# A change to a kernel

A Trainium2 kernel in Tile for eight cores. Each change is traced through the code before it is run; then its result is given, and at the end why.

## The inputs

From the reference program:

~~~python
D_MODEL = 1024
BATCH = 1
SEQ = 512
DEPTH = 1
CHUNK = 64
MIX_WIDTH = D_MODEL
CONV_W = MIX_WIDTH // 2
LRU_W = MIX_WIDTH - CONV_W
N_CONV_HEADS = 8
N_LRU_HEADS = 8
CONV_HD = CONV_W // N_CONV_HEADS
LRU_HD = LRU_W // N_LRU_HEADS
SHORT_CONV_K = 3
LRU_CONV_K = 4
LRU_C = 8.0
N_IN = 3 * CONV_W + 2 * LRU_W
PEER_HEADS = 8
PEER_TOPK = 16
N_KEYS = 128
N_EXPERTS = N_KEYS * N_KEYS
PEER_DK = 128
PEER_DK_HALF = PEER_DK // 2
PEER_BLOCK = 128
EPS = 1e-6
kernel_name = "hybrid_conv_rglru_peer_adaln_block"
_drawn_inputs = setup_float32
def setup_float32(seed: int = 0) -> dict:
    key = jax.random.key(0)
    ks = jax.random.split(key, 24)
    f32 = jnp.float32
    L = DEPTH
    def nrm(k, shape, scale):
        return jax.random.normal(k, shape, f32) * scale
    a8 = jax.random.uniform(ks[13], (L, N_LRU_HEADS, LRU_HD), f32, 0.9, 0.999)
    a_base = a8 ** (1.0 / LRU_C)
    lru_lambda = jnp.log(a_base) - jnp.log1p(-a_base)
    return {
        "x": nrm(ks[0], (BATCH, SEQ, D_MODEL), 1.0),
        "c": nrm(ks[1], (BATCH, D_MODEL), 1.0),
        "w_ada": nrm(ks[2], (L, D_MODEL, 6 * D_MODEL), 0.5 * D_MODEL ** -0.5),
        "b_ada": nrm(ks[3], (L, 6 * D_MODEL), 0.02),
        "norm1_g": 1.0 + nrm(ks[4], (L, D_MODEL), 0.02),
        "w_in": nrm(ks[5], (L, D_MODEL, N_IN), D_MODEL ** -0.5),
        "conv_a_w": nrm(ks[6], (L, SHORT_CONV_K, CONV_W), SHORT_CONV_K ** -0.5),
        "conv_b_w": nrm(ks[7], (L, LRU_CONV_K, LRU_W), LRU_CONV_K ** -0.5),
        "conv_b_b": nrm(ks[8], (L, LRU_W), 0.02),
        "w_r": nrm(ks[9], (L, N_LRU_HEADS, LRU_HD, LRU_HD), LRU_HD ** -0.5),
        "b_r": nrm(ks[10], (L, N_LRU_HEADS, LRU_HD), 0.02),
        "w_i": nrm(ks[11], (L, N_LRU_HEADS, LRU_HD, LRU_HD), LRU_HD ** -0.5),
        "b_i": nrm(ks[12], (L, N_LRU_HEADS, LRU_HD), 0.02),
        "lru_lambda": lru_lambda,
        "gn_a": 1.0 + nrm(ks[14], (L, CONV_W), 0.02),
        "gn_b": 1.0 + nrm(ks[15], (L, LRU_W), 0.02),
        "w_out": nrm(ks[16], (L, MIX_WIDTH, D_MODEL), MIX_WIDTH ** -0.5),
        "norm2_g": 1.0 + nrm(ks[17], (L, D_MODEL), 0.02),
        "w_q": nrm(ks[18], (L, D_MODEL, PEER_HEADS * PEER_DK), D_MODEL ** -0.5),
        "sub_keys": nrm(ks[19], (L, PEER_HEADS, 2, N_KEYS, PEER_DK_HALF), PEER_DK_HALF ** -0.5),
        "expert_u": nrm(ks[20], (L, N_EXPERTS, D_MODEL), D_MODEL ** -0.5),
        "expert_v": nrm(ks[21], (L, N_EXPERTS, D_MODEL), PEER_HEADS ** -0.5),
        "final_g": 1.0 + nrm(ks[22], (D_MODEL,), 0.02),
    }
def setup_float32(seed=0):
    import zlib
    import numpy as np
    out = dict(_drawn_inputs(seed))
    spreads = {}
    factors = {'norm1_g': 5.495,
     'conv_b_b': 3.281,
     'b_r': 53.912,
     'b_i': 48.931,
     'gn_a': 22.112,
     'gn_b': 53.321,
     'norm2_g': 29.417,
     'final_g': 22.299}
    for name, (base, spread) in spreads.items():
        noise = np.random.default_rng([zlib.crc32(name.encode()), seed]).standard_normal(out[name].shape)
        drawn = base * np.exp(spread * noise) if base else spread * noise
        out[name] = __import__('jax').numpy.asarray(drawn.astype(out[name].dtype))
    for name, factor in factors.items():
        out[name] = (out[name] * factor).astype(out[name].dtype)
    return out
def setup_inputs():
    return {k: jnp.asarray(v).astype(jnp.bfloat16) for k, v in setup_float32(0).items()}
~~~

## The kernel

This version passes the check below. Parts that the changes do not touch are left out, as marked.

~~~python
from concourse import mybir
import concourse.bass as bass
from concourse.masks import make_identity
ALL = ("core_a", "core_b", "hbm")
GROUPS = [list(range(8))]
BF = mybir.dt.bfloat16
HF = mybir.dt.float16
F32 = mybir.dt.float32
I32 = mybir.dt.int32
ACT = mybir.ActivationFunctionType
OP = mybir.AluOpType
AX = mybir.AxisListType
EPS = 1e-6
NEG = -3.0e38
def input_shard_spec():
    return {
        "w_ada": (None, None, ALL),
        "b_ada": (None, ALL),
        "conv_a_w": (None, None, ALL),
        "conv_b_w": (None, None, ALL),
        "conv_b_b": (None, ALL),
        "w_r": (None, ALL, None, None),
# ... lines 23 to 29 left out
def kernel(tc, ins, outs):
    nc = tc.nc
    V, S, T, G = nc.vector, nc.scalar, nc.tensor, nc.gpsimd
    def coll(dst, src, stream=None, **kw):
        with tc.collective(replica_groups=GROUPS, shared_outs=[dst], sems=1, stream=stream) as cc:
            (r,) = cc.sems
            inc = cc.remote_dma_broadcast_einops(dst, src, remote_sem=r, **kw)
            cc.wait_inc(r, inc, acquire=[dst])
    pid = nc.sync.partition_id()
    with tc.sbuf_pool(name="const", bufs=1) as cp, \
# ... lines 40 to 42 left out
        def pa(shape, dt):
            return pp.tile(shape, dt, tag="a", bufs=2, name="psa")
        def pb(shape, dt):
            return pp.tile(shape, dt, tag="b", bufs=2, name="psb")
        def pc(shape, dt):
            return pp.tile(shape, dt, tag="c", bufs=4, name="psc")
        def pu2(shape, dt):
            return pp.tile(shape, dt, tag="u", bufs=2, name="psu")
        idf = cp.tile([128, 128], F32, name="idf")
        make_identity(nc, idf[:])
        with tc.sbuf_pool(name="front", bufs=1) as fp:
            crow = fp.tile([9, 128], BF, name="crow")
            V.memset(crow[:], 0.0)
            nc.scalar.dma_start(out=crow[8:9, 64:128], in_=ins["lru_lambda"][0, :, :])
            nc.scalar.dma_start(out=crow[0:8, :], in_=ins["c"][0, :].rearrange("(k p) -> k p", p=128))
            rowsA = fp.tile([32, 128], BF, name="rowsA")
            V.memset(rowsA[:], 0.0)
            rowsB = fp.tile([16, 128], BF, name="rowsB")
            wri = fp.tile([128, 2, 64], BF, name="wri")
            cbr = fp.tile([128, 64], BF, name="cbr")
            fgrow = cp.tile([8, 128], BF, name="fgrow")
            sq, gq = nc.scalar, nc.gpsimd
            sq.dma_start(out=rowsA[0:6, :], in_=ins["b_ada"][0, :].rearrange("(k p) -> k p", p=128))
            sq.dma_start(out=rowsA[6:14, :], in_=ins["norm1_g"][0, :].rearrange("(k p) -> k p", p=128))
            gq.dma_start(out=rowsA[15:16, 64:128], in_=ins["b_r"][0, :, :])
            gq.dma_start(out=rowsA[16:17, 64:128], in_=ins["b_i"][0, :, :])
            gq.dma_start(out=rowsA[18:21, 0:64], in_=ins["conv_a_w"][0, :, :])
            gq.dma_start(out=rowsA[17:21, 64:128], in_=ins["conv_b_w"][0, :, :])
            gq.dma_start(out=rowsA[21:22, 64:128], in_=ins["conv_b_b"][:, :])
            gq.dma_start(out=wri[64:128, 0, :], in_=ins["w_r"][0, 0, :, :])
            gq.dma_start(out=wri[64:128, 1, :], in_=ins["w_i"][0, 0, :, :])
            gq.dma_start(out=cbr[64:65, :], in_=ins["conv_b_b"][:, :])
            gq.dma_start(out=rowsB[0:8, :], in_=ins["norm2_g"][0, :].rearrange("(k p) -> k p", p=128))
            gq.dma_start(out=rowsB[8:16, 0:64], in_=ins["gn_a"][0, :].rearrange("(k p) -> k p", p=64))
            gq.dma_start(out=rowsB[8:16, 64:128], in_=ins["gn_b"][0, :].rearrange("(k p) -> k p", p=64))
            gq.dma_start(out=fgrow[:], in_=ins["final_g"][:].rearrange("(k p) -> k p", p=128))
            queue = []
            def depend(late, early):
                tc.add_manual_dep(late.ins, early.ins.name,
                                  mybir.DependencyInfo(mybir.DependencyClass.Sync, mybir.DependencyReason.DATA), reason="throttle")
            def bulk(out, in_, window=5):
                d = nc.sync.dma_start(out=out, in_=in_)
                if len(queue) >= window:
                    tc.add_manual_dep(d.ins, queue[-window].ins.name,
                                      mybir.DependencyInfo(mybir.DependencyClass.Sync, mybir.DependencyReason.DATA), reason="throttle")
                queue.append(d)
                return d
            xt = fp.tile([128, 4, 1024], BF, name="xt")
            def loadx(lo):
                for tt in (lo, lo + 1):
                    bulk(xt[:, tt, :], ins["x"][0, tt * 128:(tt + 1) * 128, :])
            wada = wp.tile([128, 8, 768], BF, tag="w16", bufs=2, name="wada")
            for k in range(8):
                bulk(wada[:, k, :], ins["w_ada"][0, k * 128:(k + 1) * 128, :])
            win = fp.tile([128, 8, 5, 64], BF, name="win")
            secs = (1, 3, 2, 4, 0)
            def loadw(slot):
                bulk(win[:, :, slot, :], ins["w_in"][0, :, bass.ds(pid * 64 + secs[slot] * 512, 64)].rearrange("(k p) c -> p k c", p=128))
            loadx(0)
            for slot in (1, 0, 3, 2):
                loadw(slot)
            loadx(2)
            def uvtile(nm):
                return wp.tile([128, 1024], BF, tag="uv", bufs=16, name=nm)
            us = []
            xown = fp.tile([128, 2, 256], BF, name="xown")
            def loadu(n, win_=5):
                for i in range(len(us), n):
                    u = uvtile("u")
                    bulk(u[:], ins["expert_u"][0, i * 128:(i + 1) * 128, :], win_)
                    us.append(u)
            loadw(4)
            loadu(8)
            wout = wp.tile([128, 8, 1024], BF, tag="w16", bufs=2, name="wout")
            for hf in range(2):
                for q in range(4):
                    bulk(wout[hf * 64:(hf + 1) * 64, q * 2:(q + 1) * 2, :],
                         ins["w_out"][0, hf * 512 + q * 128:hf * 512 + (q + 1) * 128, :].rearrange("(r c) f -> c r f", c=64))
            keys = fp.tile([128, 4, 2, 2, 64], BF, name="keys")
            wq = wp.tile([128, 8, 1024], BF, tag="w16", bufs=2, name="wq")
            def loadug(lo, hi, gate):
                for i in range(lo, hi):
                    u = uvtile("u")
                    depend(bulk(u[:], ins["expert_u"][0, i * 128:(i + 1) * 128, :], 3), gate)
                    us.append(u)
            def loadwq(lo, hi, gate):
                for k in range(lo, hi):
                    d = bulk(wq[:, k, :], ins["w_q"][0, k * 128:(k + 1) * 128, :], 3)
                    depend(d, gate)
            if True:
                for hh in range(2):
                    for c in range(2):
                        d = bulk(keys[:, :, c, hh, :], ins["sub_keys"][0, hh * 4:(hh + 1) * 4, c, :, :].rearrange("h n d -> n h d"), 3)
            idh = cp.tile([128, 128], HF, name="idh")
            idb = cp.tile([128, 128], BF, name="idb")
            epst = cp.tile([128, 1], F32, name="epst")
            V.memset(epst[:], EPS)
            dum = cp.tile([128, 1], F32, name="dum")
            def preload(fn):
                S.activation(dum[:], epst[:], fn)
            preload(ACT.Tanh)
            ones = cp.tile([128, 256], BF, name="ones")
            V.memset(ones[:], 1.0)
            cin = fp.tile([128, 515], HF, name="cin")
            L = slice(64, 128)
            C = slice(0, 64)
            V.memset(cin[L, 0:3], 0.0)
            cina = fp.tile([128, 514], F32, name="cina")
            V.memset(cina[C, 0:2], 0.0)
            V.tensor_copy(idb[:], idf[:])
            V.tensor_copy(idh[:], idf[:])
            def warm(n):
                pw = pc([128, 256], F32)
                for _ in range(n):
                    T.matmul(pw[:], ones[:, 0:128], ones[:], start=True, stop=True)
            cT = pa([128, 10], BF)
            T.transpose(cT[:, 0:9], crow[:], idb[0:9, 0:9])
            ch = fp.tile([128, 8], F32, name="ch")
            V.tensor_scalar(ch[:], cT[:, 0:8], 0.5, None, OP.mult)
            cth = fp.tile([128, 8], F32, name="cth")
            S.activation(cth[:], cT[:, 0:8], ACT.Tanh, scale=0.5)
            lam = fp.tile([128, 1], F32, name="lam")[L, :]
            V.tensor_copy(lam, cT[L, 8:9])
            sm = fp.tile([128, 10], F32, name="sm")
            V.tensor_scalar(sm[L, 0:1], lam, -1.0, None, OP.mult)
            V.tensor_tensor(sm[L, 1:2], sm[L, 0:1], lam, OP.max)
            cact = fp.tile([128, 8], HF, name="cact")
# ... lines 170 to 174 left out
            mhalf = cp.tile([128, 1], F32, name="mhalf")
            V.memset(mhalf[:], -0.5)
            rT = pa([128, 32], BF)
            T.transpose(rT[:], rowsA[:], idb[0:32, 0:32])
            par = cp.tile([128, 32], F32, name="par")
# ... lines 180 to 186 left out
            sp, sn = sm[L, 8:9], sm[L, 9:10]
            V.tensor_copy(par[:], rT[:])
            cbh = fp.tile([128, 1], BF, name="cbh")
            V.tensor_copy(cbh[L, :], par[L, 21:22])
            hbp = pa([128, 2], F32)
            for w in range(2):
                T.matmul(hbp[L, w:w + 1], wri[L, w, :], cbh[L, :], start=True, stop=True)
            hb = fp.tile([128, 2], F32, name="hb")
            V.tensor_tensor(hb[L, :], hbp[L, :], par[L, 15:17], OP.add)
            V.tensor_scalar(hb[L, :], hb[L, :], 0.5, None, OP.mult)
            wg = fp.tile([128, 4, 2, 64], HF, name="wg")
            dg = fp.tile([128, 4, 64], HF, name="dg")
            da = fp.tile([128, 3, 64], F32, name="da")
            for t in range(4):
                V.tensor_scalar(wg[L, t, :, :], wri[L, :, :], par[L, 17 + t:18 + t], None, OP.mult)
                G.tensor_scalar(dg[L, t, :], idf[L, 64:128], par[L, 17 + t:18 + t], None, OP.mult)
                if t:
                    G.tensor_scalar(da[C, t - 1, :], idf[C, 0:64], par[C, 17 + t:18 + t], None, OP.mult)
            ss = fp.tile([128, 4], F32, name="ss")
            xn = fp.tile([128, 4, 1024], HF, name="xn")
            rs = fp.tile([128, 4], F32, name="rs")
            xnT = fp.tile([128, 8, 512], HF, name="xnT")
            def xsq(tt, eng):
                junk = fp.tile([128, 1024], BF, tag="junk", bufs=2, name="junk")
                if eng is S:
                    S.activation(junk[:], xt[:, tt, :], ACT.Square, accum_out=ss[:, tt:tt + 1])
                else:
                    V.scalar_tensor_tensor(junk[:], xt[:, tt, :], 1.0, xt[:, tt, :], OP.mult, OP.mult, accum_out=ss[:, tt:tt + 1])
            def xscale(tt, r):
                V.tensor_scalar(xn[:, tt, :], xt[:, tt, :], r, None, OP.mult)
            def xtr(tt):
                pt = pc([128, 8, 128], HF)
                for dt in range(8):
                    T.transpose(pt[:, dt, :], xn[:, tt, dt * 128:(dt + 1) * 128], idh[:])
                return pt
            def xev(tt, pt, eng):
                if eng is S:
                    S.activation(xnT[:, :, tt * 128:(tt + 1) * 128], pt[:], ACT.Copy)
                else:
                    V.tensor_copy(xnT[:, :, tt * 128:(tt + 1) * 128], pt[:])
            xsq(0, S)
            ps = pa([128, 6], F32)
            for j in range(6):
                for k in range(8):
                    T.matmul(ps[:, j:j + 1], wada[:, k, j * 128:(j + 1) * 128], cact[:, k:k + 1], start=(k == 0), stop=(k == 7))
            adaown = fp.tile([128, 6], F32, name="adaown")
            V.tensor_tensor(adaown[:], ps[:], par[:, 0:6], OP.add)
            ada = cp.tile([128, 8, 6], F32, name="ada")
            coll(ada[:], adaown[:], repeat="R p f -> S p R f")
            warm(8)
            xsq(1, V)
            S.activation(rs[:, 0:2], ss[:, 0:2], ACT.Sqrt, scale=1.0 / 1024, bias=epst[:])
            preload(ACT.Tanh)
            V.reciprocal(rs[:, 0:2], rs[:, 0:2])
            xscale(0, rs[:, 0:1])
            xscale(1, rs[:, 1:2])
            pt0 = xtr(0)
            pt1 = xtr(1)
            xev(0, pt0, V)
            xev(1, pt1, S)
            adaf = ada[:].rearrange("p r f -> p (r f)")
            sh1, sc1, g1c, sh2, sc2, g2c = (adaf[:, 8 * s:8 * s + 8] for s in range(6))
            UT = wp.tile([128, 8, 2048], BF, name="UT")
            ucount = [0]
            pend = []
            def ut(tag=None):
                i = ucount[0]
                ucount[0] += 1
                pt = (pc if tag == "c" else pu2)([128, 8, 128], BF)
                for dt in range(8):
                    T.transpose(pt[:, dt, :], us[i][:, dt * 128:(dt + 1) * 128], idb[:])
                pend.append((i, pt))
            def uc(eng):
                i, pt = pend.pop(0)
                if eng is S:
                    S.activation(UT[:, :, i * 128:(i + 1) * 128], pt[:], ACT.Copy)
                else:
                    V.tensor_copy(UT[:, :, i * 128:(i + 1) * 128], pt[:])
            def rsqrt(nm, src, scale, n):
                w = fp.tile([128, 2, n], F32, tag="rw" + nm, bufs=1, name="rw" + nm)
                V.tensor_scalar(w[:, 0, :], src, scale, EPS, OP.mult, OP.add)
                G.tensor_tensor(w[:, 1, :], w[:, 0, :], mhalf[:].to_broadcast([128, n]), OP.pow)
                return w[:, 1, :]
            A1 = cp.tile([128, 8], F32, name="A1")
            V.scalar_tensor_tensor(A1[:], sc1, 1.0, par[:, 6:14], OP.add, OP.mult)
            sh1h = cp.tile([128, 8], HF, name="sh1h")
            wins = fp.tile([128, 8, 5, 64], HF, name="wins")
            V.tensor_copy(sh1h[:], sh1)
            for lo in (0, 2):
                for k in range(8):
                    if k % 8 in (1, 4, 7):
                        S.activation(wins[:, k, lo:lo + 2, :], win[:, k, lo:lo + 2, :], ACT.Copy, scale=A1[:, k:k + 1])
                    else:
                        V.tensor_scalar(wins[:, k, lo:lo + 2, :], win[:, k, lo:lo + 2, :], A1[:, k:k + 1], None, OP.mult)
            for k in range(8):
                gw = G.tensor_scalar(wins[:, k, 4, :], win[:, k, 4, :], A1[:, k:k + 1], None, OP.mult)
            xsq(2, S)
            xsq(3, V)
            rsw = rsqrt("x", ss[:, 2:4], 1.0 / 1024, 2)
            gpid = nc.gpsimd.partition_id()
            for hh in range(2):
                for qd in range(4):
                    for t2 in range(2):
                        depend(G.dma_start(out=xown[qd * 32 + t2 * 16:qd * 32 + t2 * 16 + 16, hh, :],
                                    in_=ins["x"][0, bass.ds(gpid * 16 + (hh * 2 + t2) * 128, 16), qd * 256:(qd + 1) * 256]), gw)
            zb = fp.tile([128, 4], F32, name="zb")
            zbp = pa([128, 4], F32)
            for k in range(8):
# ... lines 295 to 301 left out
            HS = (slice(0, 256), slice(256, 512))
            def ft(nm, dt=F32, shape=(128, 512)):
                return fp.tile(list(shape), dt, name=nm)
# ... lines 305 to 311 left out
            g1b = ft("g1b", F32, (128, 256))
            def zmm(h, lo):
                z = pc([128, 256], F32)
                for k in range(8):
                    T.matmul(z[:], wins[:, k, lo:lo + 2, :].rearrange("p a b -> p (a b)"), xnT[:, k, HS[h]], start=(k == 0), stop=(k == 7))
                return z
            def gates_mm(h):
                ri = pc([128, 2, 256], F32)
                for w in range(2):
                    for t in range(4):
                        T.matmul(ri[L, w, :], wg[L, t, w, :], cin[L, 256 * h + t:256 * h + t + 256], start=(t == 0), stop=(t == 3))
                xp = pa([128, 256], F32)
                for t in range(4):
                    T.matmul(xp[L, :], dg[L, t, :], cin[L, 256 * h + t:256 * h + t + 256], start=(t == 0), stop=False)
                T.matmul(xp[L, :], cbr[64:65, :], ones[64:65, :], start=False, stop=True)
                return ri, xp
            def ga_tr(h, ri):
                S.activation(tr[L, HS[h]], ri[L, 0, :], ACT.Tanh, scale=0.5, bias=hb[L, 0:1])
                S.activation(ti[L, HS[h]], ri[L, 1, :], ACT.Tanh, scale=0.5, bias=hb[L, 1:2])
            def ga_av(h):
                S.activation(av[L, HS[h]], tr[L, HS[h]], ACT.Exp, scale=sn, bias=sn)
                S.activation(th[L, HS[h]], tr[L, HS[h]], ACT.Tanh, scale=sp, bias=sp)
            def ga_gt(h):
                S.activation(gt[L, HS[h]], gp[L, HS[h]], ACT.Tanh, scale=0.7978845608028654 * 0.044715)
            def gate_dve(h, xp):
                V.scalar_tensor_tensor(iu[L, HS[h]], ti[L, HS[h]], 1.0, xp[L, :], OP.add, OP.mult)
                V.tensor_tensor(m2[L, HS[h]], av[L, HS[h]], av[L, HS[h]], OP.mult)
                V.scalar_tensor_tensor(m2[L, HS[h]], m2[L, HS[h]], 1.0, th[L, HS[h]], OP.add, OP.mult)
            def ev_cin(h, z1):
                V.tensor_scalar(cin[L, 3 + 256 * h:259 + 256 * h], z1[L, :], zb[L, 0:1], None, OP.add)
            def ev_gc(h, z1):
                S.activation(gc[C, HS[h]], z1[C, :], ACT.Identity, bias=zb[C, 0:1])
            def ev_gr(h, z2):
                V.tensor_scalar(gr[L, HS[h]], z2[L, :], zb[L, 1:2], None, OP.add)
            def ev_sq(h, z2):
                S.activation(gp[L, HS[h]], z2[L, :], ACT.Square, bias=zb[L, 1:2])
            def ev_gp(h):
                V.scalar_tensor_tensor(gp[L, HS[h]], gp[L, HS[h]], 1.0 / 0.044715, gr[L, HS[h]], OP.add, OP.mult)
            def ev_cina(h, z2):
                V.scalar_tensor_tensor(cina[C, 2 + 256 * h:258 + 256 * h], z2[C, :], zb[C, 1:2], gc[C, HS[h]], OP.add, OP.mult)
            def zcmm(h):
                zc = pc([64, 2, 256], F32)
                for k in range(8):
                    T.matmul(zc[:, 0, :], wins[:, k, 4, :], xnT[:, k, HS[h]], start=(k == 0), stop=(k == 7))
                for t in range(3):
                    T.matmul(zc[:, 1, :], da[C, t, :], cina[C, 256 * h + t:256 * h + t + 256], start=(t == 0), stop=(t == 2))
                return zc
            def ev_gt(h):
                V.scalar_tensor_tensor(gt[L, HS[h]], gt[L, HS[h]], 1.0, gr[L, HS[h]], OP.add, OP.mult)
            def msqrt(h):
                S.activation(m2[L, HS[h]], m2[L, HS[h]], ACT.Sqrt, scale=0.25)
            def ev_z3(h, zc):
                S.activation(z3s[C, HS[h]], zc[:, 0, :], ACT.Identity, bias=zb[C, 2:3])
            def lru_end(h, zc):
                V.tensor_tensor(iu[L, HS[h]], iu[L, HS[h]], m2[L, HS[h]], OP.mult)
                V.tensor_tensor_scan(hs[L, HS[h]], av[L, HS[h]], iu[L, HS[h]], 0.0 if h == 0 else hs[L, 255:256], OP.mult, OP.add)
                V.tensor_tensor(Y[C, HS[h]], zc[:, 1, :], z3s[C, HS[h]], OP.mult)
                V.scalar_tensor_tensor(Y[L, HS[h]], hs[L, HS[h]], 0.5, gt[L, HS[h]], OP.mult, OP.mult)
            def ynorm_a(h):
                yt = pa([128, 256], F32)
                for t in range(2):
                    tt = h * 2 + t
                    T.transpose(yt[:, t * 128:(t + 1) * 128], Y[:, tt * 128:(tt + 1) * 128], idf[:])
                return yt
            def ynorm_s(h, yt):
                ysq = fp.tile([128, 256], F32, tag="ysq", bufs=2, name="ysq")
                S.activation(ysq[:], yt[:], ACT.Square)
                return ysq
            def ynorm_r(h, ysq):
                ys = fp.tile([128, 4], F32, tag="ys", bufs=2, name="ys")
                V.tensor_reduce(out=ys[:], in_=ysq[:].rearrange("p (a b) -> p a b", b=64), axis=AX.X, op=OP.add)
                if h == 0:
                    return rsqrt("y", ys[:], 1.0 / 64, 4)
                S.activation(ys[:], ys[:], ACT.Sqrt, scale=1.0 / 64, bias=epst[:])
                V.reciprocal(ys[:], ys[:])
                return ys[:]
            def ynorm_b(h, yt, rv):
                g = V.tensor_tensor(yn[:, HS[h]].rearrange("p (a b) -> p a b", b=64), yt[:].rearrange("p (a b) -> p a b", b=64),
                                    rv.unsqueeze(2).to_broadcast([128, 4, 64]), OP.mult)
                coll(yr[:, HS[h]], yn[:, HS[h]], stream="pf"[h], rearrange="R (S p) f -> S (R p) f", sizes=dict(S=8))
                return g
            x1 = ft("x1", F32, (128, 2, 256))
            h2s = [cp.tile([128, 8, 32], HF, name="h2_%d" % h) for h in range(2)]
            H = wp.tile([128, 2, 8, 8, 32], HF, name="H")
            x1F = cp.tile([128, 4, 128], F32, name="x1F")
            def yback(h):
                yT = pa([128, 2, 8, 16], HF)
                for t in range(2):
                    tt = h * 2 + t
                    T.transpose(yT[:, t, :, :].rearrange("p r q -> p (r q)"), yr[:, tt * 128:(tt + 1) * 128], idh[:])
                yTs = fp.tile([128, 8, 2, 16], HF, name="yTs%d" % h)
                V.tensor_tensor(yTs[:].rearrange("p r t q -> p t r q"), yT[:],
                                par2[:, 8:16].unsqueeze(1).unsqueeze(3).to_broadcast([128, 2, 8, 16]), OP.mult)
                return yTs
            def mix_out(h, yTs):
# ... lines 407 to 414 left out
                s2 = fp.tile([128, 1], F32, name="s2_%d" % h)
                jk2 = fp.tile([128, 256], BF, tag="jk2", bufs=1, name="jk2")
                S.activation(jk2[:], x1[:, h, :], ACT.Square, accum_out=s2[:])
                return s2
            def norm2(h, s2):
                sps = pa([128, 1], F32)
                T.matmul(sps[:], pair[:].rearrange("p a b -> p (a b)"), s2[:], start=True, stop=True)
                return sps
            def norm2b(h, sps):
                if h == 0:
                    r2 = fp.tile([128, 1], F32, name="r2")
                    S.activation(r2[:], sps[:], ACT.Sqrt, scale=1.0 / 1024, bias=epst[:])
                    V.reciprocal(r2[:], r2[:])
                    r2 = r2[:]
                else:
                    r2 = rsqrt("n", sps[:], 1.0 / 1024, 1)
                xn2 = fp.tile([128, 256], HF, tag="xn2", bufs=2, name="xn2")
                V.tensor_scalar(xn2[:], x1[:, h, :], r2, None, OP.mult)
                return xn2
            def h2_t(h, xn2):
                pT = pa([128, 2, 4, 32], HF)
                for j in range(2):
                    T.transpose(pT[:, j, :, :].rearrange("p a b -> p (a b)"), xn2[:, j * 128:(j + 1) * 128], idh[:])
                return pT
            def h2_e(h, pT):
                hv = fp.tile([128, 4, 2, 32], F32, tag="hv", bufs=1, name="hv")
                V.tensor_tensor(hv[:], pT[:].rearrange("p j a b -> p a j b"),
                                A2[:].rearrange("p (a j) -> p a j", j=2).unsqueeze(3).to_broadcast([128, 4, 2, 32]), OP.mult)
                g = V.tensor_tensor(h2s[h][:], hv[:].rearrange("p a j b -> p (a j) b"), sh2.unsqueeze(2).to_broadcast([128, 8, 32]), OP.add)
                coll(H[:, h, :, :, :].rearrange("p r d t -> p r (d t)"), h2s[h][:].rearrange("p d t -> p (d t)"), stream="pf"[h], repeat="R p f -> S p R f")
                return g
            z1a = zmm(0, 0)
            ev_cin(0, z1a)
            ev_gc(0, z1a)
            z2a = zmm(0, 2)
            ri0, xp0 = gates_mm(0)
            ev_sq(0, z2a)
            ev_gr(0, z2a)
            ev_gp(0)
            ev_cina(0, z2a)
            ga_tr(0, ri0)
            xscale(2, rsw[:, 0:1])
            xscale(3, rsw[:, 1:2])
            pt2 = xtr(2)
            pt3 = xtr(3)
            xev(2, pt2, V)
            ga_av(0)
            ga_gt(0)
            xev(3, pt3, S)
            z1b = zmm(1, 0)
            ev_cin(1, z1b)
            zc0 = zcmm(0)
            z2b = zmm(1, 2)
            gate_dve(0, xp0)
            ri1, xp1 = gates_mm(1)
            msqrt(0)
            ev_gt(0)
            ev_gr(1, z2b)
            ev_z3(0, zc0)
            ev_gc(1, z1b)
            ev_sq(1, z2b)
            lru_end(0, zc0)
            yt0 = ynorm_a(0)
            ev_gp(1)
            ev_cina(1, z2b)
            ga_tr(1, ri1)
            ysq0 = ynorm_s(0, yt0)
            ga_av(1)
            ga_gt(1)
            zc1 = zcmm(1)
            ut()
            rows2 = pc([128, 16], BF)
            T.transpose(rows2[:], rowsB[:], idb[0:16, 0:16])
            par2 = cp.tile([128, 16], F32, name="par2")
            rv0 = ynorm_r(0, ysq0)
            gate_dve(1, xp1)
            msqrt(1)
            ev_z3(1, zc1)
            uc(S)
            ev_gt(1)
            gy0 = ynorm_b(0, yt0, rv0)
            loadwq(0, 3, gy0)
            lru_end(1, zc1)
            gps = pc([128, 256], F32)
            for j in range(2):
                for qd in range(4):
                    T.matmul(gps[qd * 32:(qd + 1) * 32, j * 128:(j + 1) * 128], g1c[:, qd * 2 + j:qd * 2 + j + 1].to_broadcast([128, 32]),
                             idf[:], start=True, stop=True, skip_group_check=True, tile_position=(0, qd * 32))
            ut()
            yt1 = ynorm_a(1)
            ysq1 = ynorm_s(1, yt1)
            rv1 = ynorm_r(1, ysq1)
            gy1 = ynorm_b(1, yt1, rv1)
            loadwq(3, 8, gy1)
            S.activation(g1b[:], gps[:], ACT.Copy)
            uc(V)
            ut()
            ut()
            uc(S)
            uc(S)
            id2 = cp.tile([128, 64], BF, name="id2")
            id4 = cp.tile([128, 32], F32, name="id4")
            pair = cp.tile([128, 4, 32], F32, name="pair")
            V.tensor_copy(par2[:], rows2[:])
            with nc.allow_low_precision("one-hot sums are exact"):
                V.tensor_reduce(out=id4[:], in_=idf[:].rearrange("a (r p) -> a p r", p=32), axis=AX.X, op=OP.add)
                V.tensor_copy(pair[:], id4[:].unsqueeze(1).to_broadcast([128, 4, 32]))
                V.tensor_reduce(out=id2[:], in_=idf[:].rearrange("a (r p) -> a p r", p=64), axis=AX.X, op=OP.add)
            A2 = cp.tile([128, 8], F32, name="A2")
            V.scalar_tensor_tensor(A2[:], sc2, 1.0, par2[:, 0:8], OP.add, OP.mult)
            yT0 = yback(0)
            s20 = mix_out(0, yT0)
            ut()
            sps0 = norm2(0, s20)
            xn20 = norm2b(0, sps0)
            uc(S)
            ut()
            pT0 = h2_t(0, xn20)
            gh0 = h2_e(0, pT0)
            loadug(8, 11, gh0)
            yT1 = yback(1)
            uc(V)
            preload(ACT.Gelu)
            s21 = mix_out(1, yT1)
# ... lines 539 to 550 left out
            blk = cp.tile([128, 8, 16], F32, name="blk")
            oneh8 = cp.tile([8, 8, 16], F32, name="oneh8")
            gFs = cp.tile([128, 2, 128], F32, name="gFs")
            g2row = cp.tile([8, 128], F32, name="g2row")
            fgr = cp.tile([8, 128], F32, name="fgr")
# ... lines 556 to 564 left out
            keyT = cp.tile([128, 8, 128], BF, name="keyT")
            kp = pa([128, 8, 128], BF)
            kv = keys[:].rearrange("n a c h d -> n (a c) (h d)")
            for s in range(8):
                T.transpose(kp[:, s, :], kv[:, s, :], idb[:])
            V.tensor_copy(keyT[:], kp[:])
            iotan = cp.tile([128, 128], I32, name="iotan")
            G.iota(iotan[:], pattern=[[1, 128]], base=0, channel_multiplier=0)
            iotab = cp.tile([128, 128], BF, name="iotab")
            code = cp.tile([128, 54], I32, name="code")
# ... lines 575 to 579 left out
            selw = cp.tile([128, 240], BF, name="selw")
            G.memset(selw[:], 0.0)
            mask2 = cp.tile([128, 2], BF, name="mask2")
# ... lines 583 to 585 left out
            qpad = cp.tile([128, 8, 2, 64], HF, name="qpad")
            G.memset(qpad[:], 0.0)
            qps = [pa([128, 8, 64], F32) for _ in range(2)]
            for k in range(8):
                for hh in range(2):
                    for h in range(2):
                        c0 = hh * 64 + h * 32
                        T.matmul(qps[hh][c0:c0 + 32, :, :].rearrange("p a b -> p (a b)"), h2s[h][:, k, :], wq[:, k, hh * 512:(hh + 1) * 512],
                                 start=(k == 0), stop=(k == 7), skip_group_check=True, tile_position=(0, c0))
            V.tensor_copy(iotab[:], iotan[:])
            V.tensor_copy(qpad[0:64, :, 0, :], qps[0][0:64, :, :])
            S.activation(qpad[64:128, :, 1, :], qps[1][64:128, :, :], ACT.Copy)
            warm(4)
            qTs = [pa([128, 4, 128], HF) for _ in range(2)]
            for s in range(8):
                T.transpose(qTs[s // 4][:, s % 4, :], qpad[:, s, :, :].rearrange("p a b -> p (a b)"), idh[:])
            qbd = cp.tile([128, 8, 128], HF, name="qbd")
            V.tensor_copy(qbd[:, 0:4, :], qTs[0][:])
            S.activation(qbd[:, 4:8, :], qTs[1][:], ACT.Copy)
        with tc.sbuf_pool(name="back", bufs=1, reuse_waits="tile") as bp:
            vs = []
            vdma = []
            for i in range(16):
                v = uvtile("v")
                d = nc.sync.dma_start(out=v[:], in_=ins["expert_v"][0, i * 128:(i + 1) * 128, :])
                vs.append(v)
                vdma.append(d)
            act = bp.tile([128, 16, 8, 4, 16], BF, name="act")
            def uphase(h, lo, hi):
                for ip in range(lo, hi):
                    pu = pc([128, 2, 256], F32)
                    for n in range(2):
                        i = ip * 2 + n
                        while ucount[0] <= i:
                            ut()
                            uc(S)
                        for dt in range(8):
                            mm = T.matmul(pu[:, n, :], UT[:, dt, i * 128:(i + 1) * 128], H[:, h, :, dt, :], start=(dt == 0), stop=(dt == 7))
                    if h == 0 and ip == 4:
                        depend(vdma[0], mm)
                    S.activation(act[:, ip * 2:ip * 2 + 2, :, 2 * h:2 * h + 2, :].rearrange("p i r t q -> p i r (t q)"),
                                 pu[:].rearrange("p i (r t) -> p i r t", r=8), ACT.Gelu)
            pk = bp.tile([128, 8, 128], F32, name="pk")
# ... lines 629 to 635 left out
            top = bp.tile([128, 8, 16], F32, name="top")
            def topk(dst, src, shape, tag, segs):
                for s0 in range(0, segs, 2):
                    tmp = {}
                    for s in (s0, s0 + 1):
                        V.max(dst[:, s, 0:8], src[:, s, :])
                    for s in (s0, s0 + 1):
                        tmp[s] = bp.tile(shape, F32, tag=tag, bufs=2, name=tag)
                        V.match_replace(tmp[s][:], dst[:, s, 0:8], src[:, s, :], NEG)
                    for s in (s0, s0 + 1):
                        V.max(dst[:, s, 8:16], tmp[s][:])
            topk(top, pk, [128, 128], "pk2", 8)
            tv = bp.tile([128, 4, 2, 16], F32, name="tv")
            V.tensor_scalar(tv[:].bitcast(I32).rearrange("p a b c -> p (a b c)"), top[:].bitcast(I32).rearrange("p a b -> p (a b)"), ~0x7F, None, OP.bitwise_and)
            tii = bp.tile([128, 128], I32, name="tii")
            V.tensor_scalar(tii[:], top[:].bitcast(I32).rearrange("p a b -> p (a b)"), 0x7F, None, OP.bitwise_and)
            tib = bp.tile([128, 4, 2, 16], BF, name="tib")
            V.tensor_copy(tib[:].rearrange("p a b c -> p (a b c)"), tii[:])
            cand = bp.tile([128, 4, 54], F32, name="cand")
# ... lines 655 to 662 left out
            cpk = bp.tile([128, 4, 54], F32, name="cpk")
            V.scalar_tensor_tensor(cpk[:].bitcast(I32), cand[:].bitcast(I32), ~0xFF,
                                   code[:].unsqueeze(1).to_broadcast([128, 4, 54]), OP.bitwise_and, OP.bitwise_or)
            best = bp.tile([128, 4, 16], F32, name="best")
            topk(best, cpk, [128, 54], "cpk2", 4)
            bi = best[:].bitcast(I32).rearrange("p a b -> p (a b)")
            bv = bp.tile([128, 4, 16], F32, name="bv")
            V.tensor_scalar(bv[:].bitcast(I32).rearrange("p a b -> p (a b)"), bi, ~0xFF, None, OP.bitwise_and)
            be = bp.tile([128, 4, 16], F32, name="be")
# ... lines 672 to 674 left out
            bs = bp.tile([128, 4], F32, name="bs")
            V.tensor_reduce(out=bs[:], in_=be[:], axis=AX.X, op=OP.add)
            V.reciprocal(bs[:], bs[:])
            val = bp.tile([128, 3, 64], BF, name="val")
            V.tensor_tensor(val[:, 2, :].rearrange("p (a b) -> p a b", a=4), be[:], bs[:].unsqueeze(2).to_broadcast([128, 4, 16]), OP.mult)
            rq = bp.tile([128, 2, 64], I32, name="rq")
            V.tensor_scalar(rq[:, 0, :], bi, 4, 15, OP.logical_shift_right, OP.bitwise_and)
            V.tensor_scalar(rq[:, 1, :], bi, 15, None, OP.bitwise_and)
            rqb = bp.tile([128, 2, 64], BF, name="rqb")
            V.tensor_copy(rqb[:], rq[:])
            ohs = []
            for w in range(2):
                oh = bp.tile([128, 64, 16], BF, name="oh%d" % w)
# ... lines 688 to 697 left out
            vpad = bp.tile([128, 3, 2, 64], BF, name="vpad")
# ... lines 699 to 706 left out
            sel = bp.tile([128, 3, 64], F32, name="sel")
            V.tensor_copy(sel[:], sp3[:])
            selb = bp.tile([128, 64], BF, name="selb")
# ... lines 710 to 712 left out
            def onehots(tt):
                oa = bp.tile([128, 16, 128], BF, tag="oa", bufs=2, name="oa")
                ob = bp.tile([128, 16, 128], BF, tag="ob", bufs=2, name="ob")
                gs = bp.tile([128, 8, 16, 16], BF, tag="gs", bufs=2, name="gs")
                gst[tt] = (oa, ob, gs)
                for q8 in range(2):
                    t0 = tt * 16 + q8 * 8
                    if not (tt == 0 and q8 == 0):
                        G.tensor_tensor(ob[:, q8 * 8:(q8 + 1) * 8, :], iotab[:].unsqueeze(1).to_broadcast([128, 8, 128]),
                                        selb[:, t0:t0 + 8].unsqueeze(2).to_broadcast([128, 8, 128]), OP.subtract)
            def gates(tt, q4):
# ... lines 724 to 738 left out
                if q4 == 3:
                    GG = bp.tile([128, 8, 16, 16], BF, tag="GG", bufs=2, name="GG")
# ... lines 741 to 761 left out
            def mkcoef(tt):
                coef = bp.tile([128, 16, 8, 16], BF, tag="coef", bufs=2, name="coef")
                V.tensor_tensor(coef[:], act[:, :, :, tt, :], GGs[tt][:].rearrange("p r i q -> p i r q"), OP.mult)
                return coef
            prts = {}
            fst = {}
            def fin_a(tt):
                pf = pa([128, 128], F32)
                prt = prts[tt]
                for j in range(8):
                    T.matmul(pf[:], selw[:, 112 - 16 * j:240 - 16 * j], prt[:, j * 128:(j + 1) * 128], start=(j == 0), stop=(j == 7))
                xf = bp.tile([128, 128], F32, tag="xf", bufs=2, name="xf")
                V.tensor_tensor(xf[:], pf[:], gFs[:, 0, :], OP.mult)
                V.tensor_tensor(xf[:], xf[:], x1F[:, tt, :], OP.add)
                jk = bp.tile([128, 128], F32, tag="jk", bufs=2, name="jk")
                sf = bp.tile([128, 1], F32, tag="sf", bufs=2, name="sf")
                S.activation(jk[:], xf[:], ACT.Square, accum_out=sf[:])
                fst[tt] = (xf, sf)
            def fin_b(tt):
                xf, sf = fst[tt]
                pr = pa([128, 1], F32)
                T.matmul(pr[:], blk[:].rearrange("p a b -> p (a b)"), sf[:], start=True, stop=True)
                rf = bp.tile([128, 1], F32, tag="rf", bufs=2, name="rf")
                S.activation(rf[:], pr[:], ACT.Sqrt, scale=1.0 / 1024, bias=epst[:])
                V.reciprocal(rf[:], rf[:])
                of = bp.tile([128, 128], BF, tag="of", bufs=2, name="of")
                V.scalar_tensor_tensor(of[:], xf[:], rf[:], gFs[:, 1, :], OP.mult, OP.mult)
                og = bp.tile([128, 1024], BF, tag="og", bufs=2, name="og")
                coll(og[:], of[:], stream="f", repeat="R (j p) f -> S (R p) (j f)", sizes=dict(j=8))
                nc.sync.dma_start(out=outs[0][0, tt * 128:(tt + 1) * 128, :], in_=og[:])
            def send(part, pv, hf, prt, tt):
                c = slice(hf * 512, hf * 512 + 512)
                if tt < 3:
                    (V.tensor_copy if hf == 0 else (lambda o, i_: S.activation(o, i_, ACT.Copy)))(part[:, c], pv[hf][:])
                else:
                    V.tensor_copy(part[:, hf * 512:hf * 512 + 256], pv[hf][:, 0:256])
                    S.activation(part[:, hf * 512 + 256:hf * 512 + 512], pv[hf][:, 256:512], ACT.Copy)
                    coll(prt[:, c], part[:, c], stream="pf"[hf], rearrange="R (S p) f -> S (R p) f", sizes=dict(S=8))
            coef = mkcoef(0)
            for tt in range(4):
                pv = [pc([128, 512], F32) for _ in range(2)]
                part = bp.tile([128, 1024], BF, tag="part", bufs=2, name="part")
                prt = bp.tile([128, 1024], BF, tag="prt", bufs=2, name="prt")
# ... lines 805 to 832 left out
~~~

## The check

Each version is built for the chip and then run in the instruction-level simulator with its race detector on. The run must end, and the outputs must be finite and agree with the reference within bounds. A version can fail by a data race, a semaphore race, a deadlock, NaN or inf, wrong values, a read of memory that it has not written, or a refusal by the build. The simulator fills memory that was never written with NaN and refuses most reads of bytes that still belong to an earlier tile. Tile gives a tile its slot at its first write; tiles of one tag take their slots in the order in which the code first writes them, while other ready work may be reordered; a deadlock over slots is found when the kernel is built.

## Change 1, to the kernel above

~~~diff
--- before.py
+++ after.py
@@ -77,11 +77,14 @@
             gq.dma_start(out=rowsB[8:16, 64:128], in_=ins["gn_b"][0, :].rearrange("(k p) -> k p", p=64))
             gq.dma_start(out=fgrow[:], in_=ins["final_g"][:].rearrange("(k p) -> k p", p=128))
             queue = []
+            gates_on = []
             def depend(late, early):
                 tc.add_manual_dep(late.ins, early.ins.name,
                                   mybir.DependencyInfo(mybir.DependencyClass.Sync, mybir.DependencyReason.DATA), reason="throttle")
             def bulk(out, in_, window=5):
                 d = nc.sync.dma_start(out=out, in_=in_)
+                for gd in gates_on:
+                    depend(d, gd)
                 if len(queue) >= window:
                     tc.add_manual_dep(d.ins, queue[-window].ins.name,
                                       mybir.DependencyInfo(mybir.DependencyClass.Sync, mybir.DependencyReason.DATA), reason="throttle")
@@ -99,9 +102,8 @@
             def loadw(slot):
                 bulk(win[:, :, slot, :], ins["w_in"][0, :, bass.ds(pid * 64 + secs[slot] * 512, 64)].rearrange("(k p) c -> p k c", p=128))
             loadx(0)
-            for slot in (1, 0, 3, 2):
+            for slot in (1, 0):
                 loadw(slot)
-            loadx(2)
             def uvtile(nm):
                 return wp.tile([128, 1024], BF, tag="uv", bufs=16, name=nm)
             us = []
@@ -111,13 +113,6 @@
                     u = uvtile("u")
                     bulk(u[:], ins["expert_u"][0, i * 128:(i + 1) * 128, :], win_)
                     us.append(u)
-            loadw(4)
-            loadu(8)
-            wout = wp.tile([128, 8, 1024], BF, tag="w16", bufs=2, name="wout")
-            for hf in range(2):
-                for q in range(4):
-                    bulk(wout[hf * 64:(hf + 1) * 64, q * 2:(q + 1) * 2, :],
-                         ins["w_out"][0, hf * 512 + q * 128:hf * 512 + (q + 1) * 128, :].rearrange("(r c) f -> c r f", c=64))
             keys = fp.tile([128, 4, 2, 2, 64], BF, name="keys")
             wq = wp.tile([128, 8, 1024], BF, tag="w16", bufs=2, name="wq")
             def loadug(lo, hi, gate):
@@ -129,10 +124,6 @@
                 for k in range(lo, hi):
                     d = bulk(wq[:, k, :], ins["w_q"][0, k * 128:(k + 1) * 128, :], 3)
                     depend(d, gate)
-            if True:
-                for hh in range(2):
-                    for c in range(2):
-                        d = bulk(keys[:, :, c, hh, :], ins["sub_keys"][0, hh * 4:(hh + 1) * 4, c, :, :].rearrange("h n d -> n h d"), 3)
             idh = cp.tile([128, 128], HF, name="idh")
             idb = cp.tile([128, 128], BF, name="idb")
             epst = cp.tile([128, 1], F32, name="epst")
@@ -151,9 +142,9 @@
             V.memset(cina[C, 0:2], 0.0)
             V.tensor_copy(idb[:], idf[:])
             V.tensor_copy(idh[:], idf[:])
-            def warm(n):
-                pw = pc([128, 256], F32)
-                for _ in range(n):
+            def warm(n, tag="u"):
+                pw = (pc if tag == "c" else pu2)([128, 256], F32)
+                for _ in range(2 * n):
                     T.matmul(pw[:], ones[:, 0:128], ones[:], start=True, stop=True)
             cT = pa([128, 10], BF)
             T.transpose(cT[:, 0:9], crow[:], idb[0:9, 0:9])
@@ -191,6 +182,7 @@
             hbp = pa([128, 2], F32)
             for w in range(2):
                 T.matmul(hbp[L, w:w + 1], wri[L, w, :], cbh[L, :], start=True, stop=True)
+            warm(2)
             hb = fp.tile([128, 2], F32, name="hb")
             V.tensor_tensor(hb[L, :], hbp[L, :], par[L, 15:17], OP.add)
             V.tensor_scalar(hb[L, :], hb[L, :], 0.5, None, OP.mult)
@@ -230,10 +222,26 @@
                 for k in range(8):
                     T.matmul(ps[:, j:j + 1], wada[:, k, j * 128:(j + 1) * 128], cact[:, k:k + 1], start=(k == 0), stop=(k == 7))
             adaown = fp.tile([128, 6], F32, name="adaown")
-            V.tensor_tensor(adaown[:], ps[:], par[:, 0:6], OP.add)
+            gada = V.tensor_tensor(adaown[:], ps[:], par[:, 0:6], OP.add)
             ada = cp.tile([128, 8, 6], F32, name="ada")
             coll(ada[:], adaown[:], repeat="R p f -> S p R f")
-            warm(8)
+            gates_on.append(gada)
+            for slot in (3, 2):
+                loadw(slot)
+            loadx(2)
+            gates_on.clear()
+            loadw(4)
+            loadu(8)
+            wout = wp.tile([128, 8, 1024], BF, tag="w16", bufs=2, name="wout")
+            for hf in range(2):
+                for q in range(4):
+                    bulk(wout[hf * 64:(hf + 1) * 64, q * 2:(q + 1) * 2, :],
+                         ins["w_out"][0, hf * 512 + q * 128:hf * 512 + (q + 1) * 128, :].rearrange("(r c) f -> c r f", c=64))
+            if True:
+                for hh in range(2):
+                    for c in range(2):
+                        d = bulk(keys[:, :, c, hh, :], ins["sub_keys"][0, hh * 4:(hh + 1) * 4, c, :, :].rearrange("h n d -> n h d"), 3)
+            warm(6)
             xsq(1, V)
             S.activation(rs[:, 0:2], ss[:, 0:2], ACT.Sqrt, scale=1.0 / 1024, bias=epst[:])
             preload(ACT.Tanh)
@@ -242,8 +250,7 @@
             xscale(1, rs[:, 1:2])
             pt0 = xtr(0)
             pt1 = xtr(1)
-            xev(0, pt0, V)
-            xev(1, pt1, S)
+            warm(3)
             adaf = ada[:].rearrange("p r f -> p (r f)")
             sh1, sc1, g1c, sh2, sc2, g2c = (adaf[:, 8 * s:8 * s + 8] for s in range(6))
             UT = wp.tile([128, 8, 2048], BF, name="UT")
@@ -262,33 +269,29 @@
                     S.activation(UT[:, :, i * 128:(i + 1) * 128], pt[:], ACT.Copy)
                 else:
                     V.tensor_copy(UT[:, :, i * 128:(i + 1) * 128], pt[:])
+            rlast = [None]
             def rsqrt(nm, src, scale, n):
                 w = fp.tile([128, 2, n], F32, tag="rw" + nm, bufs=1, name="rw" + nm)
                 V.tensor_scalar(w[:, 0, :], src, scale, EPS, OP.mult, OP.add)
-                G.tensor_tensor(w[:, 1, :], w[:, 0, :], mhalf[:].to_broadcast([128, n]), OP.pow)
+                rlast[0] = G.tensor_tensor(w[:, 1, :], w[:, 0, :], mhalf[:].to_broadcast([128, n]), OP.pow)
                 return w[:, 1, :]
             A1 = cp.tile([128, 8], F32, name="A1")
             V.scalar_tensor_tensor(A1[:], sc1, 1.0, par[:, 6:14], OP.add, OP.mult)
             sh1h = cp.tile([128, 8], HF, name="sh1h")
             wins = fp.tile([128, 8, 5, 64], HF, name="wins")
             V.tensor_copy(sh1h[:], sh1)
-            for lo in (0, 2):
+            def wscale(lo):
                 for k in range(8):
-                    if k % 8 in (1, 4, 7):
+                    if k in (1, 4, 7):
                         S.activation(wins[:, k, lo:lo + 2, :], win[:, k, lo:lo + 2, :], ACT.Copy, scale=A1[:, k:k + 1])
                     else:
                         V.tensor_scalar(wins[:, k, lo:lo + 2, :], win[:, k, lo:lo + 2, :], A1[:, k:k + 1], None, OP.mult)
+            xev(0, pt0, V)
+            wscale(0)
+            xev(1, pt1, S)
+            wscale(2)
             for k in range(8):
                 gw = G.tensor_scalar(wins[:, k, 4, :], win[:, k, 4, :], A1[:, k:k + 1], None, OP.mult)
-            xsq(2, S)
-            xsq(3, V)
-            rsw = rsqrt("x", ss[:, 2:4], 1.0 / 1024, 2)
-            gpid = nc.gpsimd.partition_id()
-            for hh in range(2):
-                for qd in range(4):
-                    for t2 in range(2):
-                        depend(G.dma_start(out=xown[qd * 32 + t2 * 16:qd * 32 + t2 * 16 + 16, hh, :],
-                                    in_=ins["x"][0, bass.ds(gpid * 16 + (hh * 2 + t2) * 128, 16), qd * 256:(qd + 1) * 256]), gw)
             zb = fp.tile([128, 4], F32, name="zb")
             zbp = pa([128, 4], F32)
             for k in range(8):
@@ -449,58 +452,69 @@
             z2a = zmm(0, 2)
             ri0, xp0 = gates_mm(0)
             ev_sq(0, z2a)
+            xsq(2, S)
+            xsq(3, V)
+            rsw = rsqrt("x", ss[:, 2:4], 1.0 / 1024, 2)
+            rsgate = rlast[0]
+            gpid = nc.gpsimd.partition_id()
+            for hh in range(2):
+                for qd in range(4):
+                    for t2 in range(2):
+                        depend(G.dma_start(out=xown[qd * 32 + t2 * 16:qd * 32 + t2 * 16 + 16, hh, :],
+                                    in_=ins["x"][0, bass.ds(gpid * 16 + (hh * 2 + t2) * 128, 16), qd * 256:(qd + 1) * 256]), rsgate)
             ev_gr(0, z2a)
             ev_gp(0)
             ev_cina(0, z2a)
             ga_tr(0, ri0)
+            ga_av(0)
+            ga_gt(0)
             xscale(2, rsw[:, 0:1])
             xscale(3, rsw[:, 1:2])
             pt2 = xtr(2)
             pt3 = xtr(3)
+            zc0 = zcmm(0)
+            gate_dve(0, xp0)
+            ev_gt(0)
             xev(2, pt2, V)
-            ga_av(0)
-            ga_gt(0)
-            xev(3, pt3, S)
+            xev(3, pt3, V)
+            msqrt(0)
+            ev_z3(0, zc0)
             z1b = zmm(1, 0)
+            z2b = zmm(1, 2)
+            ri1, xp1 = gates_mm(1)
+            lru_end(0, zc0)
+            yt0 = ynorm_a(0)
             ev_cin(1, z1b)
-            zc0 = zcmm(0)
-            z2b = zmm(1, 2)
-            gate_dve(0, xp0)
-            ri1, xp1 = gates_mm(1)
-            msqrt(0)
-            ev_gt(0)
             ev_gr(1, z2b)
-            ev_z3(0, zc0)
             ev_gc(1, z1b)
             ev_sq(1, z2b)
-            lru_end(0, zc0)
-            yt0 = ynorm_a(0)
+            ysq0 = ynorm_s(0, yt0)
+            rv0 = ynorm_r(0, ysq0)
             ev_gp(1)
             ev_cina(1, z2b)
             ga_tr(1, ri1)
-            ysq0 = ynorm_s(0, yt0)
             ga_av(1)
             ga_gt(1)
             zc1 = zcmm(1)
+            warm(3)
+            gy0 = ynorm_b(0, yt0, rv0)
+            loadwq(0, 3, gy0)
+            gate_dve(1, xp1)
+            ev_gt(1)
+            msqrt(1)
+            ev_z3(1, zc1)
+            lru_end(1, zc1)
             ut()
+            ut()
+            uc(S)
             rows2 = pc([128, 16], BF)
             T.transpose(rows2[:], rowsB[:], idb[0:16, 0:16])
             par2 = cp.tile([128, 16], F32, name="par2")
-            rv0 = ynorm_r(0, ysq0)
-            gate_dve(1, xp1)
-            msqrt(1)
-            ev_z3(1, zc1)
-            uc(S)
-            ev_gt(1)
-            gy0 = ynorm_b(0, yt0, rv0)
-            loadwq(0, 3, gy0)
-            lru_end(1, zc1)
             gps = pc([128, 256], F32)
             for j in range(2):
                 for qd in range(4):
                     T.matmul(gps[qd * 32:(qd + 1) * 32, j * 128:(j + 1) * 128], g1c[:, qd * 2 + j:qd * 2 + j + 1].to_broadcast([128, 32]),
                              idf[:], start=True, stop=True, skip_group_check=True, tile_position=(0, qd * 32))
-            ut()
             yt1 = ynorm_a(1)
             ysq1 = ynorm_s(1, yt1)
             rv1 = ynorm_r(1, ysq1)
@@ -595,7 +609,7 @@
             V.tensor_copy(iotab[:], iotan[:])
             V.tensor_copy(qpad[0:64, :, 0, :], qps[0][0:64, :, :])
             S.activation(qpad[64:128, :, 1, :], qps[1][64:128, :, :], ACT.Copy)
-            warm(4)
+            warm(2)
             qTs = [pa([128, 4, 128], HF) for _ in range(2)]
             for s in range(8):
                 T.transpose(qTs[s // 4][:, s % 4, :], qpad[:, s, :, :].rearrange("p a b -> p (a b)"), idh[:])
~~~

### Trace

1. The hunks in order.
 - `gates_on` and `bulk`: extra Sync edges on sync-queue loads.
 - Load calls: `loadw(3)`, `loadw(2)`, `loadx(2)`, `loadw(4)`, `loadu(8)`, `wout` and `keys` move behind the `ada` collective (tags w16 and uv).
 - `warm`: tag "u" by default, `2 * n` matmuls, and new calls.
 - `gada` names the add that writes `adaown`.
 - `xev(0)`, `xev(1)` and the `wins` scaling are interleaved through `wscale`.
 - `xsq(2)`, `xsq(3)`, `rsw` and the `xown` loads move behind `ev_sq(0, z2a)`, with gate `rsgate`.
 - The middle section (`zcmm`, `gates_mm`, `ev_*`, `lru_end`, `ynorm_*`, `ut`/`uc`) is reordered: PSUM tags a, c and u, and SBUF `cin`, `cina`, `xnT`, `gc`, `gp`, `m2`.
 - Late `warm(4)` becomes `warm(2)`.

2. Gated loads. `depend(d, gd)` ties four DMAs (`loadw(3)`, `loadw(2)`, two of `loadx(2)`) to `gada`. Could the sync queue then block something that `gada` needs? `gada` reads `ps` and `par`. `ps` needs `wada`, whose eight `bulk` calls come earlier on the sync queue; `cact` and `par` come from `crow` and `rowsA`, loaded from the scalar and gpsimd queues. Nothing `gada` needs is behind the gated loads. After `gates_on.clear()` later loads carry only the window edge to an earlier DMA, so the edges point backwards only.

3. Tag w16, two slots: `wada`, `wout`, `wq`. The `wq` tile() call now stands before that of `wout`, but a slot is given at first write. `wout` is first written in the moved block, `wq` first in `loadwq(0, 3, gy0)`. The order of first writes is still `wada`, `wout`, `wq`; `wq` takes the slot of `wada` after the `ps` matmuls. Tag uv: `loadu(8)` still precedes the first `ut()`.

4. Moved loads against their readers. `wscale(0)` reads win slots 0 and 1, from the early `for slot in (1, 0)`. `wscale(2)` reads slots 2 and 3, and the G loop slot 4; all are loaded above them in the code. `xsq(2, S)` and `xsq(3, V)` read `xt[:, 2:4, :]`, written by `loadx(2)`. `keys` is read much later. Each reader follows its writer.

5. `rsw` and `xown`. `rsgate = rlast[0]` is the G power op that `rsqrt("x", ...)` has just issued, so the name is set. `xscale(2, rsw[:, 0:1])` stands after it. The `xown` DMAs follow on the gpsimd queue and depend on an earlier G op. Their reader is presumably in `mix_out`, partly left out, and is called much later.

6. Tag u, two slots. Is there a point with three live tiles? `warm(2)`, `warm(6)`, `warm(3)`, `warm(3)` each write a tile that nobody reads, released after its own matmuls. Each `[128, 256]` F32 tile is 1 KiB per partition, inside one bank, and `ones` is memset before the first. Then `ut(); ut(); uc(S)` leaves one pending, `uc(V)` takes it, and `ut(); ut(); uc(S); uc(S)` peaks at two. At the printed places the two slots suffice.

7. Tag c, four slots, in order of first write: `pt0`, `pt1`, `z1a`, `z2a`, `ri0`, `pt2`, `pt3`, `zc0`, `z1b`, `z2b`, `ri1`, `zc1`.
 - `ri0` needs `pt0` out: `xev(0, pt0, V)` is earlier.
 - `pt2` needs `pt1`: `xev(1, pt1, S)` is earlier.
 - `pt3` needs `z1a`: `ev_cin(0)` and `ev_gc(0)` are earlier.
 - `zc0` needs another of `z2a` or `ri0`: `ev_cina(0)` and `ga_tr(0)` are earlier.
 - `z1b` takes the remaining one of those; `z2b` and `ri1` take `pt2` and `pt3` after `xev(2)` and `xev(3)`.
 - `zc1` needs `zc0`, freed by `ev_z3(0)` and `lru_end(0)`.
 No cycle. Tag a: `xp0`, `xp1`, `yt0`; `yt0` needs `xp0` freed, and `gate_dve(0, xp0)` is earlier.

8. First half in the new order. `gates_mm(0)` reads `cin[L, t:t + 256]` for t = 0..3, columns 0 to 258. The memset `cin[L, 0:3]` gives 0..2, and `ev_cin(0, z1a)`, called before, writes `cin[L, 3:259]`. `zcmm(0)` reads `cina[C, t:t + 256]`, columns 0 to 257: the memset gives 0..1 and `ev_cina(0)` gives 2..257, above it in the code. `gate_dve(0)` reads `ti`, `av` and `th` from `ga_tr(0)` and `ga_av(0)`, both earlier. `ev_gt(0)` follows `ga_gt(0)`. Covered.

9. Second half in the new order. The lines now read `z1b = zmm(1, 0)`, `z2b = zmm(1, 2)`, `ri1, xp1 = gates_mm(1)`, `lru_end(0, zc0)`, `yt0 = ynorm_a(0)`, `ev_cin(1, z1b)`. In the code before the change, `ev_cin(1, z1b)` stood directly behind `z1b` and above `gates_mm(1)`. Who writes the `cin` columns that `gates_mm(1)` reads? With h = 1 it reads `cin[L, 256 + t:512 + t]`:
 - t = 0: columns 256..511.
 - t = 3: columns 259..514.
 At that place in the code the writers of `cin` are the memset (0..2) and `ev_cin(0)` (3..258). Columns 259..514 are written only by `cin[L, 3 + 256 * h:259 + 256 * h]` with h = 1, which is now later.

10. Could the scheduler repair this by moving `ev_cin(1)` up? Dependencies are taken from the access history as the instructions are traced. The matmuls of `gates_mm(1)` are traced first, so the later write of 259..514 becomes a write after read and waits for them. For the read there is no earlier writer of these columns. So on every schedule the matmuls read columns that nobody has written. The edge also removes any data race between the two.

11. What the bytes hold. `cin` is `fp.tile([128, 515], HF, name="cin")` under its own name in the first front pool, with no earlier tile at that name. No printed line writes those columns earlier, so the simulator finds never-written memory, filled with NaN. The matmuls of both `ri1` and `xp1` use it as the moving operand, so NaN would go into PSUM, then through `ga_tr(1)` and `gate_dve(1)` into `iu`, the scan and `Y`. The read comes before any of those results.

12. The other second-half reads, briefly. `zcmm(1)` reads `cina` columns 256..513, after `ev_cina(1, z2b)`. `ev_cina(1)` reads `gc` after `ev_gc(1)`. `ev_gp(1)` follows `ev_sq(1)` and `ev_gr(1)`. `msqrt(1)` follows `gate_dve(1)`. `ynorm_b(0, yt0, rv0)` follows `ynorm_r(0)`. `par2` is declared before its copy and `yback`. These stay ordered.

13. Weighing. One fault is certain on every schedule: `gates_mm(1)` now stands before `ev_cin(1, z1b)` and reads 256 `cin` columns that were never written. Nothing earlier in the trace fails. NaN would be the consequence, and with NaN filling, the report might carry that name; the first thing met is the unwritten read. The forecast is a failure by a read of unwritten memory, with NaN as the second choice.

Verdict before the run: it reads memory that it has not written, or goes out of bounds (chance of passing: 3 in 100).

### Result

The version read memory that it had not written, or went out of bounds.

~~~text
concourse.bass_interp.WorkerFailure: Worker process crashed during simulation: 1 (exit code 1), 2 (exit code 1), 3 (exit code 1), 4 (exit code 1), 5 (exit code 1), 6 (exit code 1), 7 (exit code 1), 8 (exit code 1)
Worker 1 raised RuntimeError: Attempt to read data for sbuf tensor cin_165 (id: 24) accessed memory that's partially uninitialized
(The other workers' errors are in this exception's `raised`, and on stderr.)
~~~

## Trying a fix

Steps 9 to 11 found it: `cin_165` in the message is the tile `cin`, partly uninitialized because columns 259 to 514 lack a writer before `gates_mm(1)`. The repair must trace `ev_cin(1, z1b)` before those matmuls; directly behind `z1b`, its only new input is ready.

~~~diff
--- before.py
+++ after.py
@@ -481,9 +481,9 @@
             ev_z3(0, zc0)
             z1b = zmm(1, 0)
+            ev_cin(1, z1b)
             z2b = zmm(1, 2)
             ri1, xp1 = gates_mm(1)
             lru_end(0, zc0)
             yt0 = ynorm_a(0)
-            ev_cin(1, z1b)
             ev_gr(1, z2b)
             ev_gc(1, z1b)
~~~

`ev_cin(1, z1b)` then writes columns 259 to 514 and `ev_cin(0, z1a)` has written 256 to 258, so all of 256 to 514 is covered before `gates_mm(1)`. No tile is added and the first-write order of tags a and c stays. `z1b` is still held until `ev_gc(1)`, ahead of `rows2`. The remaining risk is a fault in left-out lines or the moved loads, hidden by this early stop. Chance of passing: 90 in 100.

The patched version passed the check.

The pass confirms that `gates_mm(1)` now finds all its `cin` columns written, and that no later fault was hidden; the patched version was not run on a chip. The patch cures the fault and keeps the reordering, except that `ev_cin(1, z1b)` is now traced ahead of `zmm(1, 2)`, `gates_mm(1)`, `lru_end(0, zc0)` and `ynorm_a(0)`, which the change had put before it.

## Why change 1 failed

Tile derives its dependencies from access history: a read traced before its writer gets no edge from it, and the later write is held behind the read. Before the change the trace order protected these lines, since `ev_cin(1, z1b)` stood above `gates_mm(1)`.

A chip would be harmed: by the code, the gates of the second half would be computed from whatever bytes lay in `cin`.

The trace in hindsight. Steps 9 and 10 decided it, and the passing run of the patched version bears them out. The first run settles the doubt of step 13, since the unwritten read was reported rather than NaN.

Step 2 is too short where it says that later loads carry only the window edge: those of `loadwq` and `loadug` also carry a gate edge, in the printed calls to `gy0`, `gy1` or `gh0`. Each of these three gates is traced before its loads, so these edges point backwards too. Outside `bulk`, `depend(vdma[0], mm)` ties the first `expert_v` load to a matmul traced after it, so not every edge on a later load points backwards; the change leaves that line alone, and the passing build and run show no deadlock from it.

Step 5 guessed at the reader of `xown` ("presumably in `mix_out`"), a part left out. Step 11's "No printed line" likewise leaves unseen lines open; the message agrees with it.

To carry over. When calls that write and read one buffer by column range are reordered, list for each reader the columns it takes and check that every one has a writer traced above it, because Tile makes a later-traced write wait for the read.
